# A change to a kernel

A Trainium2 kernel in raw Bass. Each change is traced through the code before it is run; then its result is given, and at the end why.

## The inputs

From the reference program:

~~~python
D_MODEL = 1024
BATCH = 1
SEQ = 1024
DEPTH = 1
CHUNK = 64
WINDOW = 128
WIN_CHUNKS = WINDOW // CHUNK
KEY_BLOCK = WIN_CHUNKS * CHUNK
HEAD_DIM = 64
ATTN_WIDTH = D_MODEL // 2
N_Q_HEADS = ATTN_WIDTH // HEAD_DIM
N_KV_HEADS = 2
Q_PER_KV = N_Q_HEADS // N_KV_HEADS
KV_WIDTH = N_KV_HEADS * HEAD_DIM
POOL_WIDTH = D_MODEL - ATTN_WIDTH
POOL_WINDOWS = (2, 4, 8, 16)
N_POOL_GROUPS = len(POOL_WINDOWS)
POOL_GROUP_DIM = POOL_WIDTH // N_POOL_GROUPS
IN_WIDTH = ATTN_WIDTH + 2 * KV_WIDTH + POOL_WIDTH
MIX_WIDTH = ATTN_WIDTH + POOL_WIDTH
D_FF = -(-8 * D_MODEL // (3 * 256)) * 256
N_BUCKETS = 32
MAX_DISTANCE = 128
EPS = 1e-6
NEG_INF = -1e30
N_MOD = 6
kernel_name = "hybrid_swa_sink_pool_block"
_drawn_inputs = setup_inputs
def setup_inputs(seed: int = 0) -> dict:
    key = jax.random.key(seed)
    ks = jax.random.split(key, 20)
    f32 = jnp.float32
    nrm = lambda k, shape, s: jax.random.normal(k, shape, f32) * s
    return {
        "x": nrm(ks[0], (BATCH, SEQ, D_MODEL), 1.0),
        "c": nrm(ks[1], (BATCH, D_MODEL), 1.0),
        "w_ada": nrm(ks[2], (DEPTH, D_MODEL, N_MOD * D_MODEL), 0.5 * D_MODEL ** -0.5),
        "b_ada": nrm(ks[3], (DEPTH, N_MOD * D_MODEL), 0.1),
        "norm1_gain": 1.0 + nrm(ks[4], (DEPTH, D_MODEL), 0.05),
        "w_in": nrm(ks[5], (DEPTH, D_MODEL, IN_WIDTH), D_MODEL ** -0.5),
        "q_gain": 1.0 + nrm(ks[6], (DEPTH, HEAD_DIM), 0.05),
        "k_gain": 1.0 + nrm(ks[7], (DEPTH, HEAD_DIM), 0.05),
        "attn_sinks": nrm(ks[8], (DEPTH, N_Q_HEADS), 0.5),
        "rel_bias_table": nrm(ks[9], (N_BUCKETS, N_Q_HEADS), 0.5),
        "w_pool": nrm(ks[10], (DEPTH, N_POOL_GROUPS, POOL_GROUP_DIM, POOL_GROUP_DIM), POOL_GROUP_DIM ** -0.5),
        "pool_scale": 1.0 + nrm(ks[11], (DEPTH, POOL_WIDTH), 0.1),
        "attn_out_gain": 1.0 + nrm(ks[12], (DEPTH, ATTN_WIDTH), 0.05),
        "pool_out_gain": 1.0 + nrm(ks[13], (DEPTH, POOL_WIDTH), 0.05),
        "w_out": nrm(ks[14], (DEPTH, MIX_WIDTH, D_MODEL), MIX_WIDTH ** -0.5),
        "norm2_gain": 1.0 + nrm(ks[15], (DEPTH, D_MODEL), 0.05),
        "w_gate": nrm(ks[16], (DEPTH, D_MODEL, D_FF), D_MODEL ** -0.5),
        "w_up": nrm(ks[17], (DEPTH, D_MODEL, D_FF), D_MODEL ** -0.5),
        "w_down": nrm(ks[18], (DEPTH, D_FF, D_MODEL), D_FF ** -0.5),
    }
def setup_inputs(seed=0):
    import zlib
    import numpy as np
    out = dict(_drawn_inputs(seed))
    spreads = {}
    factors = {'norm1_gain': 4.099,
     'q_gain': 8.0,
     'k_gain': 8.0,
     'attn_sinks': 8.0,
     'attn_out_gain': 5.202,
     'pool_out_gain': 5.202,
     'norm2_gain': 4.005}
    for name, (base, spread) in spreads.items():
        noise = np.random.default_rng([zlib.crc32(name.encode()), seed]).standard_normal(out[name].shape)
        drawn = base * np.exp(spread * noise) if base else spread * noise
        out[name] = __import__('jax').numpy.asarray(drawn.astype(out[name].dtype))
    for name, factor in factors.items():
        out[name] = (out[name] * factor).astype(out[name].dtype)
    return out
~~~

## The kernel

This version passes the check below. Parts that the changes do not touch are left out, as marked.

~~~python
import math
from contextlib import ExitStack
import numpy as np
import concourse.bass as bass
from concourse import mybir
ALU = mybir.AluOpType
ACT = mybir.ActivationFunctionType
AX = mybir.AxisListType
F32 = mybir.dt.float32
F32R = mybir.dt.float32r
P = 128
EPS = 1e-6
# ... lines 13 to 35 left out
def build_program(nc, x, c, w_ada, b_ada, norm1_gain, w_in, q_gain, k_gain, attn_sinks, rel_bias_table,
                  w_pool, pool_scale, attn_out_gain, pool_out_gain, w_out, norm2_gain, w_gate, w_up,
                  w_down, identity, onehot, inv_count, out):
    SEQ, D = x.shape[1], x.shape[2]
    NT = SEQ // P
    KT = D // P
# ... lines 42 to 50 left out
    HALF = 512
# ... lines 52 to 59 left out
    bs_dram = nc.dram_tensor("bs_scratch", (3, P, KT // 2, 2, 512), F32, kind="Internal").ap()
    with ExitStack() as ctx:
        def sb(name, shape, dt=F32, at=None):
            return (at or ctx).enter_context(nc.sbuf_tensor(name, shape, dt))
        def sem(name):
            return ctx.enter_context(nc.semaphore(name))
# ... lines 66 to 85 left out
        def place(name, shape, offset, dt=F32):
            return nc.alloc_sbuf_tensor_at(name, shape, dt, offset=offset)
# ... lines 88 to 93 left out
        KB = 1024
        BASE = nc.sbuf_base
# ... lines 96 to 98 left out
        GU = XIN + 32 * KB
# ... lines 100 to 129 left out
        psc_bc = pt_sb[:, 1]
        h_hi = place("h_hi", [P, KT, SEQ], BASE, F32R)
        m_raw = place("m_raw", [P, KT, SEQ], BASE + 32 * KB)
        h_lo = place("h_lo", [P, KT, SEQ], BASE + 32 * KB, F32R)
        wo_hi = place("wo_hi", [P, KT, D], BASE + 64 * KB, F32R)
        wo_raw = place("wo_raw", [P, KT, D], RAW)
        wo_lo = place("wo_lo", [P, KT, D], RAW, F32R)
        x1 = place("x1", [P, NT, D], XIN)
        xn2 = [place(f"xn2_{b}", [P, D], GU + 4 * b * KB) for b in range(4)]
        stg = [place(f"stg{b}", [P, 2, KT // 2, P], GU + (16 + 4 * b) * KB, F32R) for b in range(2)]
        tmp3 = g1bc[:, 0:HALF]
        g2_stage = place("g2_stage", [P, 3, D], GU + 24 * KB)
        g2_acc = place("g2_acc", [P, D], GU + 40 * KB)
        raw_w = [place("raw_g", [P, KT, 2 * P], GU + 24 * KB), place("raw_u", [P, KT, 2 * P], GU + 32 * KB)]
        ring = [[place(f"ring{m}{b}", [P, 2, KT // 2, P], (GU + (40 + 4 * m) * KB, BASE + (64 + 4 * m) * KB)[b], F32R)
                 for b in range(2)] for m in range(2)]
        s1 = [place(f"s1_{m}", [P, KT // 2, P], BASE + (72 + 2 * m) * KB) for m in range(2)]
# ... lines 147 to 152 stand in the diff
        silu_sb = g1bc[:, HALF:]
        act_hi = place("act_hi", [P, 2, SEQ], GU, F32R)
        act_lo = place("act_lo", [P, 2, SEQ], GU + 8 * KB, F32R)
        wd_hi = place("wd_hi", [P, 2, D], BASE + 104 * KB, F32R)
        wd_lo = place("wd_lo", [P, 2, D], GU + 16 * KB, F32R)
        raw_d = place("raw_d", [P, 2, D], BASE + 120 * KB)
        ps = ctx.enter_context(nc.psum_tensor("ps", [P, 8, HALF], F32))
        def bank(b):
            return ps[:, b, :]
# ... lines 162 to 167 left out
        KG = QG + 1
        NV = KG + 1
        SCALE1, SHIFT1, GATE1, SHIFT2, SCALE2, GATE2 = 1, 0, 2, 3, 4, 5
# ... lines 171 to 178 stand in the diff
        HALF0 = (0, 1, 3, 5)
        HALF1 = (2, 4, 6, 7)
        TILES = HALF0 + HALF1
# ... lines 182 to 192 stand in the diff
        NPROD = 7
        A11, A12, S2, S3, A22, S1, S4 = range(NPROD)
        GA, GB, GC = (0, 1), (2, 3), (4, 5)
        DB = (6, 7, 4, 5)
        const_in = sem("const_in")
# ... lines 198 to 210 left out
        g2_red_done = sem("g2_red_done")
# ... lines 212 to 231 left out
        wpl_done = sem("wpl_done")
# ... lines 233 to 266 left out
        mhi_done, mlo_done = sem("mhi_done"), sem("mlo_done")
        oa_chain, op_chain = sem("oa_chain"), sem("op_chain")
        x1a_done, x1_done = sem("x1a_done"), sem("x1_done")
        ss2_done, rs2_done, xn2_done = sem("ss2_done"), sem("rs2_done"), sem("xn2_done")
        x2T_done, h2_evac, h2hi_done, h2_done = sem("x2T_done"), sem("h2_evac"), sem("h2hi_done"), sem("h2_done")
# ... lines 272 to 277 stand in the diff
        wd_scaled, wd_hi_done, wd_lo_done = sem("wd_scaled"), sem("wd_hi_done"), sem("wd_lo_done")
        silu_done, gated_done, acthi_done, actlo_done = (sem("silu_done"), sem("gated_done"),
                                                         sem("acthi_done"), sem("actlo_done"))
# ... lines 281 to 292 left out
        def a_block(m, o):
            f, k = {A11: (0, 0), A12: (0, 1), A22: (1, 1)}[o]
# ... lines 295 to 297 left out
        def a_source(m, o):
            return {S1: s1, S2: s2, S3: s3, S4: s2}[o][m][:, :, :] if o in (S1, S2, S3, S4) else a_block(m, o)
        SUMS = ((S1, 0), (S3, 0), (S1, 1), (S3, 1), (S2, 0), (S2, 1), (S4, 0), (S4, 1))
        def summed(p, o, m):
            return 8 * p + SUMS.index((o, m)) + 1
        def prod(p, o, m):
            return 2 * NPROD * p + 2 * o + m + 1
        def slot_free(eng, p, o, m, first):
            if not first or o >= 2:
                eng.wait_ge(prod_done, prod(p, o, m) - 4)
        def t_source(t, w):
            xt, xs = xn2[XBUF[t]], xn2[XBUF[PARTNER[t]]]
# ... lines 310 to 317 stand in the diff
        @block.sync
        def _(sp):
            sp.dma_start(ident[:, :], identity).then_inc(c_in, 16)
            sp.dma_start(vrow[0:KT, :], c[0].rearrange("(r p) -> r p", p=P)).then_inc(c_in, 16)
            for v, mm in enumerate((SCALE1, SHIFT1)):
                for k in range(KT):
                    sp.dma_start(first_view(v, k), wa_d[k * P:(k + 1) * P, mm * D:(mm + 1) * D]).then_inc(ada_in[v][k], 16)
# ... lines 325 to 327 left out
            for n, (mm, k) in enumerate(pieces):
                if n >= RING:
                    sp.wait_ge(ada_used, n - RING + 1)
                sp.dma_start(piece_view(n), wa_d[k * P:(k + 1) * P, mm * D:(mm + 1) * D]).then_inc(stage_in[n % RING], 16)
# ... lines 332 to 337 left out
            def load_raw(p, m, first=False):
                if not first:
                    sp.wait_ge(a_sum, summed(p - 1, S4, m))
                sp.dma_start(raw_w[m][:, :, :], (wg_d, wu_d)[m][:, bass.ds(p * 2 * P, 2 * P)].rearrange(
# ... lines 342 to 350 stand in the diff
                if not first:
# ... lines 352 to 357 stand in the diff
                u = HALF1.index(t)
                for h in range(2):
                    sp.dma_start(bs_dram[STREAMED.index(w)][:, :, h, u * P:(u + 1) * P], stg[c % 2][:, h].bitcast(F32)
                                 ).then_inc(stg_out[c % 2], 16)
# ... lines 362 to 364 left out
            def load_mixed(t):
                sp.wait_ge(mixed_out, 16 * (t + 1))
                sp.dma_start(m_raw[:, :, tok(t)], mixed_dram[t].rearrange("p (k t) -> p k t", k=KT)
# ... lines 368 to 378 left out
            for k in range(KT):
                if k >= 3:
                    sp.wait_ge(g2_used, k - 2)
                sp.dma_start(g2_stage[:, k % 3, :], wa_d[k * P:(k + 1) * P, GATE2 * D:(GATE2 + 1) * D]
                             ).then_inc(stage_in[k % 3], 16)
            store_stage(2, T3)
            store_stage(2, T4)
            store_stage(2, B22)
            sp.wait_ge(g2_acc_done, 1)
            load_raw(0, 0, first=True)
            load_raw(0, 1, first=True)
            store_stage(4, T3)
# ... lines 391 to 423 stand in the diff
            for u, t in enumerate(TILES):
                sp.wait_ge(down_evac, 2 * NT * (NPAIR - 1) + 2 * (u + 1))
                sp.dma_start(out_d[t * P:(t + 1) * P, :], x1[:, t, :]).then_inc(out_sem, 16)
            sp.wait_ge(out_sem, 16 * NT)
        @block.scalar
        def _(act):
# ... lines 430 to 498 left out
            act.dma_start(invc[:, :, :], inv_count.partition_broadcast(P)).then_inc(const_in, 16)
            act.dma_start(wpl[:, :, :], w_pool[0].rearrange("g c d -> c g d")).then_inc(const_in, 16)
            act.dma_start(psc_bc, pool_scale[0].rearrange("(g d) -> g d", g=NP).partition_broadcast(P)
                          ).then_inc(const_in, 16)
            with nc.allow_non_contiguous_dma(reason="eight sinks"):
                for h in range(2):
                    act.dma_start(sinks[h * HD:(h + 1) * HD, :],
                                  attn_sinks[0].rearrange("(r h) -> h r", h=2)[h].partition_broadcast(HD)
                                  ).then_inc(const_in, 16)
# ... lines 508 to 531 left out
            def split_m(t):
                act.wait_ge(piece_in[t], 32)
                act.activation(h_hi[:, :, tok(t)], m_raw[:, :, tok(t)], ACT.Copy).then_inc(mhi_done, 1)
# ... lines 535 to 537 left out
            for it in range(NT + 2):
# ... lines 539 to 542 left out
                if it == 1:
                    act.dma_start(g1bc[:, :], b_ada[0, GATE1 * D:(GATE1 + 1) * D].partition_broadcast(P)).then_inc(gate_in, 16)
                    act.dma_start(g2bc[:, :], b_ada[0, GATE2 * D:(GATE2 + 1) * D].partition_broadcast(P)).then_inc(gate_in, 16)
# ... lines 546 to 635 left out
            def a_high(p, o, m, par, first=False):
                if o in (S1, S2, S3, S4):
                    act.wait_ge(a_sum, summed(p, o, m))
                else:
                    act.wait_ge(raw_in[m], 16 * p + 16)
                slot_free(act, p, o, m, first)
                act.activation(ring[m][(par + o) % 2][:, 0], a_source(m, o), ACT.Copy).then_inc(a_hi, 1)
            def copy_p1(p, m, first=False):
                act.wait_ge(prod_done, prod(p, A11, m))
                if not first:
                    act.wait_ge(actlo_done, 4 * p - 2)
                act.activation(p1s[m][:, :], bank(GA[m]), ACT.Copy).then_inc(p1_copied, 1)
            def silu_c11(p, first=False):
                act.wait_ge(prod_done, prod(p, A12, 0))
# ... lines 650 to 655 left out
            def act_high(src, q, n, p, number):
                act.wait_ge(gated_done, 4 * p + number)
                act.activation(act_hi[:, q, n * HALF:(n + 1) * HALF], src, ACT.Copy).then_inc(acthi_done, 1)
            def down_high(p, first=False):
                if not first:
                    act.wait_ge(down_chain, 2 * NT * p)
                for q in range(2):
                    act.wait_ge(wd_scaled, 2 * p + q + 1)
                    act.activation(wd_hi[:, q, :], raw_d[:, q, :], ACT.Copy).then_inc(wd_hi_done, 1)
            def h2_high(t):
                act.wait_ge(h2_evac, t + 1)
                act.activation(h_hi[:, :, tok(t)], xn2[XBUF[t]][:, :].rearrange("p (k t) -> p k t", k=KT),
                               ACT.Copy).then_inc(h2hi_done, 1)
            def h2_rows_act(t):
                act.wait_ge(x2T_done, t + 1)
                for k in range(KT // 2, KT):
                    last = act.activation(xn2[XBUF[t]][:, k * P:(k + 1) * P], ps[:, 5, (k % 4) * P:(k % 4 + 1) * P],
                                          ACT.Identity, scale=a2[:, k:k + 1], bias=mod_col[:, 3, k:k + 1])
                last.then_inc(t_rows, 1)
            def t_high(t, w):
                if w == B22:
# ... lines 677 to 683 stand in the diff
                act.activation(t_dest(t, w, 0), t_source(t, w), ACT.Copy).then_inc(t_hi, 1)
            def square_x1(t):
                act.wait_ge(x1_done, t + 1)
                if t in (4, 5):
                    act.wait_ge(t_lo, 5)
                if t in (6, 7):
                    act.wait_ge(t_lo, 10)
                act.activation(xn2[XBUF[t]][:, :], x1[:, t, :], ACT.Square, accum_out=ss2[:, t:t + 1]).then_inc(ss2_done, 1)
            def norm_x1(t):
                act.wait_ge(rs2_done, t + 1)
                act.activation(xn2[XBUF[t]][:, :], x1[:, t, :], ACT.Copy, scale=rs2[:, t:t + 1]).then_inc(xn2_done, 1)
# ... lines 695 to 731 stand in the diff
            a_high(0, S3, 1, 0, first=True)
            t_high(6, T4)
            t_high(7, T4)
            silu_c11(0, first=True)
            a_high(0, A22, 0, 0, first=True)
            a_high(0, A22, 1, 0, first=True)
            t_high(6, T1)
            t_high(7, T1)
            t_high(6, B22)
            t_high(7, B22)
            a_high(0, S1, 0, 0, first=True)
            a_high(0, S1, 1, 0, first=True)
            act_high(silu_sb, 0, 0, 0, 1)
            down_high(0, first=True)
            def second_half(p, par, last=False):
                a_high(p, S4, 0, par)
                silu_in_place(p1s, p, 5)
                a_high(p, S4, 1, par)
                act_high(p1s[1][:, :], 1, 0, p, 2)
                if not last:
                    a_high(p + 1, A11, 0, 1 - par)
                silu_in_place(u3s, p, 7)
                if not last:
                    a_high(p + 1, A11, 1, 1 - par)
                act_high(u3s[1][:, :], 1, 1, p, 3)
                if not last:
                    a_high(p + 1, A12, 0, 1 - par)
                silu_in_place(u2s, p, 9)
                if not last:
                    a_high(p + 1, A12, 1, 1 - par)
                act_high(u2s[1][:, :], 0, 1, p, 4)
            def first_half(p, par):
                copy_p1(p, 0)
                a_high(p, S2, 0, par)
                copy_p1(p, 1)
                a_high(p, S2, 1, par)
                a_high(p, S3, 0, par)
                silu_c11(p)
                a_high(p, S3, 1, par)
                a_high(p, A22, 0, par)
                a_high(p, A22, 1, par)
                a_high(p, S1, 0, par)
                a_high(p, S1, 1, par)
                act.wait_ge(down_chain, 2 * NT * (p - 1) + NT)
                act_high(silu_sb, 0, 0, p, 1)
                down_high(p)
            def pair_step(p, par, last=False):
# ... lines 779 to 784 stand in the diff
            pair_step(NPAIR - 2, 1)
            pair_step(NPAIR - 1, 0, last=True)
        @block.gpsimd
        def _(pool):
# ... lines 789 to 800 left out
            def rsqrt_mean(dst, mean, src, n, done):
                link(pool.tensor_scalar(mean, src, 1.0 / n, EPS, ALU.mult, ALU.add))
                pool.tensor_tensor(dst, mean, mhalf[:, 0:src.shape[-1]], ALU.pow).then_inc(done, 1)
            def rms_x(t):
                pool.wait_ge(ssx_done, t + 1)
                rsqrt_mean(rsx[:, t:t + 1], msx[:, t:t + 1], ssx[:, t:t + 1], D, rsx_done)
# ... lines 807 to 809 left out
            def m_low(t):
                pool.wait_ge(mhi_done, t + 1)
                pool.tensor_tensor(h_lo[:, :, tok(t)], m_raw[:, :, tok(t)], h_hi[:, :, tok(t)].bitcast(F32),
# ... lines 813 to 820 stand in the diff
                    b = a % 2
                    pool.wait_ge(pT_evac, a + 1)
# ... lines 823 to 832 left out
                if it == NT:
                    m_low(0)
# ... lines 835 to 840 stand in the diff
                    m_low(1)
                if 1 <= z:
                    rms_mix(z - 1)
            m_low(2)
            rms_mix(NT - 1)
# ... lines 846 to 853 stand in the diff
                    pool.tensor_tensor(raw_d[:, q, :], raw_d[:, q, :], g2bc[:, :], ALU.mult).then_inc(wd_scaled, 1)
            def low_down(p):
                for q in range(2):
                    pool.wait_ge(wd_hi_done, 2 * p + q + 1)
                    pool.tensor_tensor(wd_lo[:, q, :], raw_d[:, q, :], wd_hi[:, q, :].bitcast(F32),
# ... lines 859 to 866 stand in the diff
                low_down(p)
        @block.vector
        def _(dve):
# ... lines 870 to 877 left out
            dve.tensor_tensor(cact[:, 0, :], bank(3)[:, 0:KT], cact[:, 2, :], ALU.mult).then_inc(cact_done, 1)
            dve.wait_ge(cact_done, 1)
            def small_vectors():
                dve.wait_ge(vcol_ps, 1)
                link(dve.tensor_copy(vcol[:, 0:NV], bank(7)[:, 0:NV]))
                dve.tensor_scalar(vcol[:, QG:QG + 1], vcol[:, QG:QG + 1], HD ** -0.5, None, ALU.mult).then_inc(vcol_done, 1)
# ... lines 884 to 912 left out
            def fold_gate2(k):
                dve.wait_ge(stage_in[k % 3], 16 * (len(pieces) // RING + k // 3 + 1))
                if k == 0:
                    dve.tensor_scalar(g2_acc[:, :], g2_stage[:, 0, :], cact[:, 0, 0:1], None, ALU.mult).then_inc(g2_used, 1)
# ... lines 917 to 921 left out
            def take_gate2():
                dve.wait_ge(g2_red_done, 1)
# ... lines 924 to 945 left out
            def probs(a, ch):
# ... lines 947 to 949 left out
                dve.tensor_tensor(s_sb[:, ch], s_sb[:, ch], rden[:, ch, :].unsqueeze(2).broadcast_to([P, NPR, P]),
                                  ALU.mult).then_inc(prob_done, 1)
            def bias_tiles():
                dve.wait_ge(const_in, 16 * 5)
                dve.wait_ge(wpl_done, 1)
                dve.tensor_scalar(nsinks[:, :], sinks[:, :], -1.0, None, ALU.mult)
                dve.wait_ge(bias_in, 32)
                dve.tensor_copy(bias[:, 1, :, 0:CHUNK], bias[:, 0, :, CHUNK:P])
                dve.tensor_copy(bias[:, 1, :, CHUNK:P], bias[:, 0, :, 0:CHUNK])
                dve.tensor_copy(bias[:, 2, :, 0:CHUNK], bias[:, 0, :, CHUNK:P])
                dve.memset(bias[:, 2, :, CHUNK:P], NEG).then_inc(bias_done, 1)
                link(dve.memset(win_b[:, :, 0:1], 0.0))
            def scale_wo(it):
                for k in SCALED[it]:
                    dve.wait_ge(wo_in[k // 4], 16 * 4)
                    dve.scalar_tensor_tensor(out=wo_raw[:, k, :], in0=wo_raw[:, k, :], scalar=gmix[:, k:k + 1],
                                             in1=g1bc[:, :], op0=ALU.mult, op1=ALU.mult).then_inc(wo_scaled, 1)
            def wo_low(k):
                dve.wait_ge(wo_hi_done, k + 1)
                dve.tensor_tensor(wo_lo[:, k, :], wo_raw[:, k, :], wo_hi[:, k, :].bitcast(F32),
                                  ALU.subtract).then_inc(wo_lo_done, 1)
            def mixed_sum(t, part):
                if part == 0:
                    dve.wait_ge(rsm_done, t + 1)
                    dve.wait_ge(xres_in[t // 4], 16)
                    dve.wait_ge(oa_chain, t + 1)
# ... lines 976 to 990 left out
            def h_low(t):
# ... lines 992 to 994 left out
                dve.tensor_tensor(ht_lo[:, t % 2].rearrange("p k t -> p (k t)"), xn[:, t % 2, :],
                                  ht_hi[:, t % 2].rearrange("p k t -> p (k t)").bitcast(F32),
                                  ALU.subtract).then_inc(hlo_done, 1)
            def wi_low(j):
                dve.wait_ge(wi_hi_done, j + 1)
                dve.tensor_tensor(wi_lo[:, j, :], wi_raw[:, j, :], wi_hi[:, j, :].bitcast(F32),
                                  ALU.subtract).then_inc(wi_lo_done, 1)
            def h_low_first(half, high, done):
                dve.wait_ge(high, 1)
                ks = slice(half * KT // 2, (half + 1) * KT // 2)
                dve.tensor_tensor(ht_lo[:, 0, ks].rearrange("p k t -> p (k t)"), xn[:, 0, half * HALF:(half + 1) * HALF],
                                  ht_hi[:, 0, ks].rearrange("p k t -> p (k t)").bitcast(F32),
                                  ALU.subtract).then_inc(done, 1)
# ... lines 1008 to 1019 left out
            wi_low(4)
            wi_low(5)
# ... lines 1022 to 1028 stand in the diff
                    scale_wo(it)
                if it == NT:
                    wo_low(0)
# ... lines 1032 to 1063 left out
                if 0 <= a < NT:
# ... lines 1065 to 1068 left out
                    for g in range(NP):
                        w = (win_a if g % 2 == 0 else win_b)[:, g, HALO:]
                        if a == 0:
                            link(dve.tensor_tensor(mix_p[:, g, :], w, invc[:, g, :], ALU.mult))
                            last = dve.tensor_tensor(mix_p[:, g, :], mix_p[:, g, :], e[:, g, HALO:], ALU.subtract)
                        else:
                            last = dve.scalar_tensor_tensor(out=mix_p[:, g, :], in0=w, scalar=1.0 / WINDOWS[g],
                                                            in1=e[:, g, HALO:], op0=ALU.mult, op1=ALU.subtract)
# ... lines 1077 to 1086 left out
                if it < NT:
# ... lines 1088 to 1091 left out
                    kv = qkv[:, QW:QW + NKV * HD].rearrange("p (h d) -> p h d", d=HD)
                    dve.tensor_tensor(qn[:, :, :], qv, rs_qk[:, 0:NQ].unsqueeze(2).broadcast_to([P, NQ, HD]), ALU.mult)
                    for d in range(2):
# ... lines 1095 to 1100 stand in the diff
                    link(dve.tensor_tensor(s[:, :, 0:2, :], s[:, :, 0:2, :], s[:, :, 2:4, :], ALU.add))
                    if z >= 1:
                        dve.wait_ge(ssm_ps, z)
# ... lines 1104 to 1108 left out
                if it < NT:
                    for n in range(sum(FOLDS[:it]), sum(FOLDS[:it + 1])):
# ... lines 1111 to 1116 left out
            def h2_rows(t):
                dve.wait_ge(x2T_done, t + 1)
                count = KT // 2 if t in HALF1 else KT
                for k in range(count):
                    if t in HALF1 and k == count - 1:
                        dve.wait_ge(t_rows, HALF1.index(t) + 1)
                    last = dve.tensor_scalar(xn2[XBUF[t]][:, k * P:(k + 1) * P], ps[:, 4 + k // 4, (k % 4) * P:(k % 4 + 1) * P],
                                             a2[:, k:k + 1], mod_col[:, 3, k:k + 1], ALU.mult, ALU.add)
                last.then_inc(h2_evac, 1)
            def h2_low(t):
                dve.wait_ge(h2hi_done, HALF0.index(t) + 1)
                dve.tensor_tensor(h_lo[:, :, tok(t)], xn2[XBUF[t]][:, :].rearrange("p (k t) -> p k t", k=KT),
                                  h_hi[:, :, tok(t)].bitcast(F32), ALU.subtract).then_inc(h2_done, 1)
            def t_sums(t):
                xt, xs = xn2[XBUF[t]], xn2[XBUF[PARTNER[t]]]
                n = 4 * HALF1.index(t)
                lo, up = slice(0, HALF), slice(HALF, D)
                dve.wait_ge(h2_evac, t + 1)
                dve.tensor_tensor(tmp3, xt[:, up], xt[:, lo], ALU.subtract).then_inc(t_sum, 1)
                dve.wait_ge(t_sum, n + 1)
# ... lines 1137 to 1143 stand in the diff
                dve.tensor_tensor(t_dest(t, w, 1), t_source(t, w), t_dest(t, w, 0).bitcast(F32), ALU.subtract
                                  ).then_inc(t_lo, 1)
            def a_low(p, o, m, par):
                dve.wait_ge(a_hi, prod(p, o, m))
                r = ring[m][(par + o) % 2]
                dve.tensor_tensor(r[:, 1], a_source(m, o), r[:, 0].bitcast(F32), ALU.subtract).then_inc(a_lo, 1)
            def a_sum13(p, m, first=False):
                dve.wait_ge(raw_in[m], 16 * p + 16)
                if not first:
                    dve.wait_ge(a_lo, prod(p - 1, S1, m))
                dve.tensor_tensor(s1[m][:, :, :], a21(m), a_block(m, A22), ALU.add).then_inc(a_sum, 1)
                dve.tensor_tensor(s3[m][:, :, :], a_block(m, A11), a21(m), ALU.subtract).then_inc(a_sum, 1)
            def a_sum2(p, m, first=False):
                dve.wait_ge(a_sum, summed(p, S1, m))
                if not first:
                    dve.wait_ge(a_lo, prod(p - 1, S4, m))
                dve.tensor_tensor(s2[m][:, :, :], s1[m][:, :, :], a_block(m, A11), ALU.subtract).then_inc(a_sum, 1)
            def a_sum4(p, m):
                dve.wait_ge(a_lo, prod(p, A22, m))
                dve.tensor_tensor(s2[m][:, :, :], a_block(m, A12), s2[m][:, :, :], ALU.subtract).then_inc(a_sum, 1)
            def take_sum(dst, src, m, banks, p, o):
                dve.wait_ge(prod_done, prod(p, o, m))
                dve.tensor_tensor(dst[m][:, :], src[m][:, :], bank(banks[m]), ALU.add).then_inc(taken, 1)
            def gate(dst, silu, up, p, number):
                dve.wait_ge(silu_done, 4 * p + number)
                dve.tensor_tensor(dst, silu, up, ALU.mult).then_inc(gated_done, 1)
            def act_low(src, q, n, p, number):
                dve.wait_ge(acthi_done, 4 * p + number)
                cols = slice(n * HALF, (n + 1) * HALF)
                dve.tensor_tensor(act_lo[:, q, cols], src, act_hi[:, q, cols].bitcast(F32), ALU.subtract
                                  ).then_inc(actlo_done, 1)
            def add_down(p, j):
                u, n = j // NH, j % NH
# ... lines 1177 to 1220 stand in the diff
            t_low(7, T4)
            dve.wait_ge(p1_copied, 1)
            take_sum(u2s, p1s, 0, GB, 0, S2)
            a_low(0, A22, 0, 0)
            dve.wait_ge(p1_copied, 2)
            take_sum(u2s, p1s, 1, GB, 0, S2)
            a_low(0, A22, 1, 0)
            a_sum4(0, 0)
            a_sum4(0, 1)
            t_low(6, T1)
            t_low(7, T1)
            take_sum(u3s, p1s, 0, GB, 0, S3)
            t_low(6, B22)
            t_low(7, B22)
            take_sum(u3s, p1s, 1, GB, 0, S3)
            a_low(0, S1, 0, 0)
            a_low(0, S1, 1, 0)
            gate(silu_sb, silu_sb, bank(GA[1]), 0, 1)
            act_low(silu_sb, 0, 0, 0, 1)
            a_sum13(1, 0)
            a_sum13(1, 1)
# ... lines 1242 to 1306 left out
        def _(pe):
            def mm3(dst, s_hi, s_lo, m_hi, m_lo, start, stop, onto=False):
                pe.matmul(dst, s_hi, m_hi, start=start, stop=False, skip_group_check=onto)
                pe.matmul(dst, s_hi, m_lo, start=False, stop=False, skip_group_check=onto)
                return pe.matmul(dst, s_lo, m_hi, start=False, stop=stop, skip_group_check=onto)
# ... lines 1312 to 1404 left out
            def pool_linear(t):
                pe.wait_ge(mixp_done, t + 1)
                pe.wait_ge(pT_evac, t + 1)
                pe.wait_ge(wpl_done, 1)
# ... lines 1409 to 1419 left out
            def out_chain(t, part):
# ... lines 1421 to 1426 left out
                last.then_inc((oa_chain, op_chain)[part], 1)
            for it in range(NT + 2):
                a, z = it - 1, it - 2
                if it == NT + 1:
                    keep_busy(12)
                    pe.wait_ge(mlo_done, 1)
# ... lines 1433 to 1461 left out
                if it == NT + 1:
                    pe.wait_ge(mlo_done, 2)
# ... lines 1464 to 1522 left out
            for t in range(1, NT):
                if t + 1 < NT:
                    pe.wait_ge(mlo_done, t + 2)
# ... lines 1526 to 1533 left out
                if t == NT - 3:
                    pe.wait_ge(g2_acc_done, 1)
                    for n in range(NH):
                        last = pe.matmul(bank(6 + n), ones[:, :], g2_acc[:, n * HALF:(n + 1) * HALF], start=True, stop=True)
                    last.then_inc(g2_red_done, 1)
            def product(p, o, m, par, dst, start, tokens, k0):
                pe.wait_ge(a_lo, prod(p, o, m))
                r = ring[m][(par + o) % 2]
                for k in range(KT // 2):
# ... lines 1543 to 1557 stand in the diff
            def products_a(p, par, first=False):
                for m in range(2):
# ... lines 1560 to 1564 left out
                    product(p, A11, m, par, GA, True, FIRST, 0)
                if first:
                    transpose_x2(NT - 1)
                for m in range(2):
                    pe.wait_ge(p1_copied, 2 * p + m + 1)
                    product(p, A12, m, par, GA, False, FIRST, KT // 2)
            def products_b(p, par, first=False):
                for m in range(2):
                    if first:
                        pe.wait_ge(t_lo, T_ORDER.index((7, T2)) + 1)
                        pe.wait_ge(x1_done, NT)
# ... lines 1576 to 1588 stand in the diff
                    pe.wait_ge(down_evac, NT * NH * p)
                for m in range(2):
                    product(p, S1, m, par, GC, True, SECOND, 0)
                for m in range(2):
                    pe.wait_ge(taken, 10 * p + 7 + m)
                    stream_product(p, S4, m, par, GC, False, 2)
            def down(p):
                pe.wait_ge(wd_lo_done, 2 * p + 2)
                for j in range(NT * NH):
# ... lines 1598 to 1604 left out
                    for q in range(2):
                        rows = slice(u * P, (u + 1) * P)
                        col = slice(n * HALF, (n + 1) * HALF)
                        last = mm3(bank(DB[j % 4]), act_hi[:, q, rows], act_lo[:, q, rows],
# ... lines 1609 to 1638 left out
~~~

## The check

Each version is built for the chip and then run in the instruction-level simulator with its race detector on. The run must end, and the outputs must be finite and agree with the reference within bounds. A version can fail by a data race, a semaphore race, a deadlock, NaN or inf, wrong values, a read of memory that it has not written, or a refusal by the build. The simulator fills memory that was never written with NaN and refuses most reads of bytes that still belong to an earlier tile. The race detector takes semaphore waits and drains, with what follows from them, as order. Queue order serves between TensorE's matmuls and transposes, except in the row-tile case below; on another engine it does not order a compute instruction's write after an earlier compute instruction's read, whatever the distance. It also counts as data races, when nothing orders them, two engines on one PSUM bank and 32-partition quadrant, reads included; two matmuls from different row tiles of one tiling mode into one bank and quadrant; and two Pool instructions in which different Q7 cores both read or both write the same 16 partitions, the cores being counted from each operand's start partition. A wait on an engine's compute instruction covers its earlier compute instructions. Most reads of SBUF or PSUM bytes last written under another tensor's name are refused, padding included.

## Change 1, to the kernel above

~~~diff
--- before.py
+++ after.py
@@ -147,6 +147,7 @@
         s2 = [place(f"s2_{m}", [P, KT // 2, P], BASE + (76 + 2 * m) * KB) for m in range(2)]
         s3 = [place(f"s3_{m}", [P, KT // 2, P], BASE + (96 + 2 * m) * KB) for m in range(2)]
         bs = place("bs", [P, KT // 2, 2, HALF], BASE + 80 * KB, F32R)
+        bs2 = [place(f"bs2_{h}", [P, KT // 2, HALF], BASE + (104 + 16 * h) * KB, F32R) for h in range(2)]
         p1s = [place(f"p1s_{m}", [P, HALF], BASE + (100 + 2 * m) * KB) for m in range(2)]
         u2s = [place(f"u2s_{m}", [P, HALF], BASE + (112 + 2 * m) * KB) for m in range(2)]
         u3s = [place(f"u3s_{m}", [P, HALF], BASE + (116 + 2 * m) * KB) for m in range(2)]
@@ -171,8 +172,8 @@
         BG = (GATE1, SCALE2, SHIFT2)
         ADA = (SCALE1, SHIFT1, *BG, GATE2)
         pieces = [(mm, k) for mm in BG for k in range(KT)]
-        FOLDS = (3, 5, 5, 5, 5, 1, 0, 0)
-        SCALED = ((), (), (), (), (), (0, 1, 2), (3, 4, 5), (6, 7))
+        FOLDS = (4, 4, 4, 4, 4, 4, 0, 0)
+        SCALED = ((), (), (), (), (), (), (0, 1, 2, 3, 4), (5, 6, 7))
         DVE_FIRST = ((0, 2, 4, 6, 7), tuple(range(KT)))
         SUMMED = {2: GATE1, 4: SCALE2, 6: SHIFT2}
         assert sum(FOLDS) == len(BG) * KT
@@ -182,11 +183,12 @@
         PARTNER = dict(zip(HALF1, HALF0))
         XBUF = (0, 1, 2, 3, 0, 2, 1, 0)
         T3, T2, T4, T1, B22 = "T3", "T2", "T4", "T1", "B22"
-        T_ORDER = [(t, w) for t in (2, 4) for w in (T3, T4, B22, T2, T1)] + [
+        T_ORDER = [(t, w) for t in (2, 4) for w in (T3, T4, T2, T1, B22)] + [
             (6, T3), (6, T2), (7, T2), (7, T3), (6, T4), (7, T4), (6, T1), (7, T1), (6, B22), (7, B22)]
         STREAMED = (T3, T4, B22)
-        STG_ORDER = [x for x in T_ORDER if x[1] in STREAMED]
+        STG_ORDER = [x for x in T_ORDER if x[1] == B22 or x[1] in STREAMED and x[0] < 6]
         FOLD2 = {1: (0, 1), 2: (2, 3, 4), 4: (5, 6, 7)}
+        assert len(STG_ORDER) == 8
         def tok(t):
             u = TILES.index(t)
             return slice(u * P, (u + 1) * P)
@@ -272,6 +274,7 @@
         raw_in, rd_in = (sem("rg_in"), sem("ru_in")), sem("rd_in")
         t_rows, t_sum, t_hi, t_lo = sem("t_rows"), sem("t_sum"), sem("t_hi"), sem("t_lo")
         stg_out = [sem(f"stg_out{b}") for b in range(2)]
+        t_back, t_out = sem("t_back"), sem("t_out")
         bs_in, bs_used = sem("bs_in"), sem("bs_used")
         a_sum, a_hi, a_lo = sem("a_sum"), sem("a_hi"), sem("a_lo")
         prod_done, p1_copied, taken = sem("prod_done"), sem("p1_copied"), sem("taken")
@@ -310,8 +313,13 @@
             v = {T3: tmp3, T1: xt[:, 0:HALF], B22: xt[:, HALF:], T2: xs[:, 0:HALF], T4: xs[:, HALF:]}[w]
             return v.rearrange("p (k t) -> p k t", k=KT // 2)
         def t_dest(t, w, low):
-            if w in STREAMED:
+            if (t, w) in STG_ORDER:
                 return stg[STG_ORDER.index((t, w)) % 2][:, low]
+            cols = slice(HALF1.index(t) * P, (HALF1.index(t) + 1) * P)
+            if w == T3:
+                return bs[:, :, low, cols]
+            if w == T4:
+                return bs2[low][:, :, cols]
             k = slice(0, KT // 2) if w == T1 else slice(KT // 2, KT)
             return (h_lo if low else h_hi)[:, k, tok(t)]
         block = ctx.enter_context(nc.Block())
@@ -342,9 +350,11 @@
                     "(k p) n -> p k n", p=P)).then_inc(raw_in[m], 16)
             def load_stream(p, n, first=False):
                 for k in range(KT // 2):
-                    if not first and k < KT // 2 - 1:
-                        sp.wait_ge(bs_used, (KT // 2 - 1) * (3 * p + n - 1) + k + 1)
-                    elif not first:
+                    if k < KT // 2 - 1:
+                        sp.wait_ge(bs_used, (KT // 2 - 1) * (3 * p + n - 2) + k + 1)
+                    elif first:
+                        sp.wait_ge(prod_done, prod(0, S3, 1))
+                    else:
                         sp.wait_ge(prod_done, (prod(p, S4, 1) - 2 * NPROD, prod(p, S3, 1), prod(p, A22, 1))[n])
                     sp.dma_start(bs[:, k].bitcast(F32), bs_dram[n][:, k]).then_inc(bs_in, 16)
             def load_down(p, first=False):
@@ -352,6 +362,12 @@
                     sp.wait_ge(wd_lo_done, 2 * p)
                 sp.dma_start(raw_d[:, :, :], wd_d[bass.ds(p * 2 * P, 2 * P), :].rearrange("(q p) n -> p q n", p=P)
                              ).then_inc(rd_in, 16)
+            def store_direct(t, w):
+                sp.wait_ge(t_lo, T_ORDER.index((t, w)) + 1)
+                u = HALF1.index(t)
+                for h in range(2):
+                    sp.dma_start(bs_dram[STREAMED.index(w)][:, :, h, u * P:(u + 1) * P], t_dest(t, w, h).bitcast(F32)
+                                 ).then_inc(t_out, 16)
             def store_stage(t, w):
                 c = STG_ORDER.index((t, w))
                 sp.wait_ge(t_lo, T_ORDER.index((t, w)) + 1)
@@ -391,33 +407,33 @@
             store_stage(4, T4)
             store_stage(4, B22)
             sp.wait_ge(op_chain, NT)
-            load_down(0, first=True)
-            store_stage(6, T3)
-            store_stage(7, T3)
-            store_stage(6, T4)
+            sp.wait_ge(stg_out[0], 32 * 3)
+            sp.wait_ge(stg_out[1], 32 * 3)
+            sp.dma_start(bs[:, :, :, 0:2 * P].bitcast(F32), bs_dram[0][:, :, :, 0:2 * P]).then_inc(t_back, 16)
+            for h in range(2):
+                sp.dma_start(bs2[h][:, :, 0:2 * P].bitcast(F32), bs_dram[1][:, :, h, 0:2 * P]).then_inc(t_back, 16)
+            store_direct(6, T3)
+            store_direct(7, T3)
+            store_direct(6, T4)
+            store_direct(7, T4)
+            load_raw(1, 0)
+            load_raw(1, 1)
+            store_stage(6, B22)
+            store_stage(7, B22)
+            sp.wait_ge(t_out, 32 * 4)
             sp.wait_ge(stg_out[0], 32 * 4)
             sp.wait_ge(stg_out[1], 32 * 4)
-            load_stream(0, 0, first=True)
-            store_stage(7, T4)
-            load_raw(1, 0)
-            load_raw(1, 1)
-            sp.wait_ge(stg_out[1], 32 * 5)
-            load_stream(0, 1)
-            store_stage(6, B22)
-            store_stage(7, B22)
-            sp.wait_ge(stg_out[0], 32 * 6)
-            sp.wait_ge(stg_out[1], 32 * 6)
-            load_stream(0, 2)
-            load_down(1)
+            load_stream(0, 2, first=True)
+            sp.wait_ge(prod_done, prod(0, A22, 1))
+            load_down(0, first=True)
             def pair_loads(p, last=False):
                 load_stream(p, 0)
+                load_down(p)
                 if not last:
                     load_raw(p + 1, 0)
                     load_raw(p + 1, 1)
                 load_stream(p, 1)
                 load_stream(p, 2)
-                if not last:
-                    load_down(p + 1)
             with sp.Fori(1, NPAIR - 1) as p:
                 pair_loads(p)
             pair_loads(NPAIR - 1, last=True)
@@ -677,7 +693,7 @@
                     act.wait_ge(t_rows, HALF1.index(t) + 1)
                 else:
                     act.wait_ge(t_sum, 4 * HALF1.index(t) + (T3, T1, T2, T4).index(w) + 1)
-                if w in STREAMED:
+                if (t, w) in STG_ORDER:
                     c = STG_ORDER.index((t, w))
                     if c >= 2:
                         act.wait_ge(stg_out[c % 2], 32 * (c // 2))
@@ -695,37 +711,38 @@
             split_m(2)
             evac_ssm(NT - 1)
             for t in range(NT - 1):
+                if t - 1 in HALF1:
+                    h2_rows_act(t - 1)
                 square_x1(t)
                 if t - 1 in HALF0:
                     h2_high(t - 1)
-                if t - 1 in HALF1:
-                    h2_rows_act(t - 1)
                 if t + 3 < NT:
                     split_m(t + 3)
-                if t == 6:
-                    act.wait_ge(g2_red_done, 1)
-                    a_high(0, A11, 0, 0, first=True)
-                    a_high(0, A11, 1, 0, first=True)
                 norm_x1(t)
                 if t - 1 in HALF1:
                     t_high(t - 1, T3)
                     t_high(t - 1, T4)
-                    t_high(t - 1, B22)
                     t_high(t - 1, T2)
                     t_high(t - 1, T1)
-            act.wait_ge(oa_chain, NT)
-            a_high(0, A12, 0, 0, first=True)
-            a_high(0, A12, 1, 0, first=True)
+                    t_high(t - 1, B22)
+                if t == 5:
+                    act.wait_ge(g2_red_done, 1)
+                    a_high(0, A11, 0, 0, first=True)
+                    a_high(0, A11, 1, 0, first=True)
+                    act.wait_ge(oa_chain, NT)
+                    a_high(0, A12, 0, 0, first=True)
+                    a_high(0, A12, 1, 0, first=True)
+            h2_rows_act(6)
             square_x1(7)
-            h2_rows_act(6)
+            act.wait_ge(t_back, 16 * 3)
+            t_high(6, T3)
             copy_p1(0, 0, first=True)
+            a_high(0, S2, 0, 0, first=True)
             norm_x1(7)
-            t_high(6, T3)
+            copy_p1(0, 1, first=True)
+            h2_rows_act(7)
             t_high(6, T2)
-            a_high(0, S2, 0, 0, first=True)
-            copy_p1(0, 1, first=True)
             a_high(0, S2, 1, 0, first=True)
-            h2_rows_act(7)
             t_high(7, T2)
             t_high(7, T3)
             a_high(0, S3, 0, 0, first=True)
@@ -779,6 +796,7 @@
                 first_half(p, par)
                 second_half(p, par, last)
             second_half(0, 0)
+            down_high(0, first=True)
             with act.Fori(0, (NPAIR - 3) // 2) as j:
                 pair_step(2 * j + 1, 1)
                 pair_step(2 * j + 2, 0)
@@ -813,8 +831,6 @@
                                    ALU.subtract).then_inc(mlo_done, 1)
             rms_x(0)
             rms_x(1)
-            pool.wait_ge(const_in, 16 * 5)
-            pool.tensor_tensor(wpl[:, :, :], wpl[:, :, :], psc_bc, ALU.mult).then_inc(wpl_done, 1)
             for it in range(NT + 2):
                 a, z = it - 1, it - 2
                 if 0 <= a < NT:
@@ -835,6 +851,9 @@
                 if it < NT:
                     pool.wait_ge(ssqk_done, it + 1)
                     rsqrt_mean(rs_qk[:, :], ms_qk[:, :], ss_qk[:, :], HD, rsqk_done)
+                if it == 0:
+                    pool.wait_ge(const_in, 16 * 5)
+                    pool.tensor_tensor(wpl[:, :, :], wpl[:, :, :], psc_bc, ALU.mult).then_inc(wpl_done, 1)
                 if it + 2 < NT:
                     rms_x(it + 2)
                 if it == NT:
@@ -846,8 +865,6 @@
             for t in range(NT):
                 pool.wait_ge(ss2_done, t + 1)
                 rsqrt_mean(rs2[:, t:t + 1], ms2[:, t:t + 1], ss2[:, t:t + 1], D, rs2_done)
-                if t + 3 < NT:
-                    m_low(t + 3)
             def scale_down(p):
                 pool.wait_ge(rd_in, 16 * p + 16)
                 for q in range(2):
@@ -859,8 +876,8 @@
                                       ALU.subtract).then_inc(wd_lo_done, 1)
             pool.wait_ge(g2_done, 1)
             scale_down(0)
-            pool.wait_ge(stg_out[0], 32 * 6)
-            pool.wait_ge(stg_out[1], 32 * 6)
+            pool.wait_ge(stg_out[0], 32 * 4)
+            pool.wait_ge(stg_out[1], 32 * 4)
             low_down(0)
             with pool.Fori(1, NPAIR) as p:
                 scale_down(p)
@@ -1022,7 +1039,6 @@
             wi_low(6)
             wi_low(7)
             h_low(1)
-            bias_tiles()
             for it in range(NT + 2):
                 a, z = it - 1, it - 2
                 if it == NT - 1:
@@ -1095,6 +1111,8 @@
                         last = dve.tensor_tensor(kn[:, :, d, :], kv,
                                                  rs_qk[:, NQ:].unsqueeze(2).broadcast_to([P, NKV, HD]), ALU.mult)
                     last.then_inc(qkn_done, 1)
+                if it == 0:
+                    bias_tiles()
                 if 0 <= z:
                     dve.wait_ge(sqm_done, z + 1)
                     s = sq_m[:, :, :].rearrange("p (g k) t -> p g k t", g=2)
@@ -1137,7 +1155,10 @@
                 dve.tensor_tensor(xt[:, lo], xt[:, lo], xs[:, lo], ALU.subtract).then_inc(t_sum, 1)
                 dve.wait_ge(t_sum, n + 2)
                 dve.tensor_tensor(xs[:, lo], xt[:, up], xt[:, lo], ALU.subtract).then_inc(t_sum, 1)
-                dve.wait_ge(t_sum, n + 3)
+            def t_sum4(t):
+                xs = xn2[XBUF[PARTNER[t]]]
+                lo, up = slice(0, HALF), slice(HALF, D)
+                dve.wait_ge(t_sum, 4 * HALF1.index(t) + 3)
                 dve.tensor_tensor(xs[:, up], xs[:, up], xs[:, lo], ALU.subtract).then_inc(t_sum, 1)
             def t_low(t, w):
                 dve.wait_ge(t_hi, T_ORDER.index((t, w)) + 1)
@@ -1177,44 +1198,54 @@
                 dve.wait_ge(down_chain, NT * NH * p + j + 1)
                 xt = x1[:, TILES[u], n * HALF:(n + 1) * HALF]
                 dve.tensor_tensor(xt, xt, bank(DB[j % 4]), ALU.add).then_inc(down_evac, 1)
+            def m_low(t):
+                dve.wait_ge(mhi_done, t + 1)
+                dve.tensor_tensor(h_lo[:, :, tok(t)], m_raw[:, :, tok(t)], h_hi[:, :, tok(t)].bitcast(F32),
+                                  ALU.subtract).then_inc(mlo_done, 1)
             mixed_sum(0, 1)
             for t in range(1, NT):
                 if t + 1 < NT:
                     mixed_sum(t + 1, 0)
+                if t == NT - 2:
+                    a_low(0, A11, 0, 0)
+                    a_low(0, A11, 1, 0)
+                    dve.wait_ge(oa_chain, NT)
+                    a_low(0, A12, 0, 0)
+                    a_low(0, A12, 1, 0)
+                    a_sum13(0, 0, first=True)
+                    a_sum13(0, 1, first=True)
                 mixed_sum(t, 1)
+                if t + 2 < NT:
+                    m_low(t + 2)
                 if t < NT - 1:
                     h2_rows(t - 1)
+                    if t == NT - 2:
+                        a_sum2(0, 0, first=True)
                     if t - 1 in HALF0:
                         h2_low(t - 1)
                     else:
                         t_sums(t - 1)
+                        t_sum4(t - 1)
                         t_low(t - 1, T3)
                         t_low(t - 1, T4)
-                        t_low(t - 1, B22)
                         t_low(t - 1, T2)
                         t_low(t - 1, T1)
+                        t_low(t - 1, B22)
                     for k in FOLD2.get(t, ()):
                         fold_gate2(k)
-                if t == NT - 2:
-                    a_low(0, A11, 0, 0)
-                    a_low(0, A11, 1, 0)
-                    dve.wait_ge(oa_chain, NT)
-                    a_sum13(0, 0, first=True)
-                    a_sum13(0, 1, first=True)
-                    a_sum2(0, 0, first=True)
-                    a_sum2(0, 1, first=True)
-                    a_low(0, A12, 0, 0)
-                    a_low(0, A12, 1, 0)
+            a_sum2(0, 1, first=True)
             h2_rows(6)
             t_sums(6)
+            t_sum4(6)
             t_low(6, T3)
-            t_low(6, T2)
             a_low(0, S2, 0, 0)
-            a_low(0, S2, 1, 0)
             h2_rows(7)
             t_sums(7)
+            t_low(6, T2)
+            a_low(0, S2, 1, 0)
             t_low(7, T2)
             t_low(7, T3)
+            t_sum4(7)
             a_low(0, S3, 0, 0)
             a_low(0, S3, 1, 0)
             t_low(6, T4)
@@ -1543,15 +1574,16 @@
                     last = mm3(bank(dst[m]), r[:, 0, k, :], r[:, 1, k, :], h_hi[:, k0 + k, tokens], h_lo[:, k0 + k, tokens],
                                start and k == 0, k == KT // 2 - 1, not start)
                 last.then_inc(prod_done, 1)
-            def stream_product(p, o, m, par, dst, start, n):
+            def stream_product(p, o, m, par, dst, start, n, direct=None):
                 pe.wait_ge(a_lo, prod(p, o, m))
-                if m == 0:
-                    pe.wait_ge(bs_in, 64 * (3 * p + n + 1))
+                if m == 0 and not direct:
+                    pe.wait_ge(bs_in, 64 * (3 * p + n - 1))
                 r = ring[m][(par + o) % 2]
                 for k in range(KT // 2):
-                    last = mm3(bank(dst[m]), r[:, 0, k, :], r[:, 1, k, :], bs[:, k, 0, :], bs[:, k, 1, :],
+                    b_hi, b_lo = (bs2[0][:, k, :], bs2[1][:, k, :]) if direct == T4 else (bs[:, k, 0, :], bs[:, k, 1, :])
+                    last = mm3(bank(dst[m]), r[:, 0, k, :], r[:, 1, k, :], b_hi, b_lo,
                                start and k == 0, k == KT // 2 - 1, not start)
-                    if m == 1 and k < KT // 2 - 1:
+                    if m == 1 and k < KT // 2 - 1 and direct != T4:
                         last.then_inc(bs_used, 1)
                 last.then_inc(prod_done, 1)
             FIRST, SECOND = slice(0, HALF), slice(HALF, SEQ)
@@ -1576,13 +1608,18 @@
                     else:
                         pe.wait_ge(taken, 10 * p - 5 + m)
                     product(p, S2, m, par, GB, True, SECOND, KT // 2)
+                if first:
+                    pe.wait_ge(t_back, 16 * 3)
+                    pe.wait_ge(t_lo, T_ORDER.index((7, T3)) + 1)
                 for m in range(2):
                     pe.wait_ge(taken, 10 * p + 1 + m)
-                    stream_product(p, S3, m, par, GB, False, 0)
+                    stream_product(p, S3, m, par, GB, False, 0, T3 if first else None)
             def products_c(p, par, first=False):
+                if first:
+                    pe.wait_ge(t_lo, T_ORDER.index((7, T4)) + 1)
                 for m in range(2):
                     pe.wait_ge(taken, 10 * p + 3 + m)
-                    stream_product(p, A22, m, par, GB, False, 1)
+                    stream_product(p, A22, m, par, GB, False, 1, T4 if first else None)
                 if first:
                     pe.wait_ge(t_lo, T_ORDER.index((7, T1)) + 1)
                 else:
~~~

### Trace

1. Inventory, in diff order.
 - `bs2[h]` placed at BASE+104 and +120 KB.
 - `FOLDS`, `SCALED`, `T_ORDER` and `STG_ORDER` changed.
 - `t_back` and `t_out` added; `t_dest` sends T3/T4 of tiles 6, 7 into `bs`/`bs2`.
 - `load_stream` thresholds lowered by one stream; `store_direct` added; the SP tail reordered and `load_down(0)` delayed.
 - ACT: `h2_rows_act` moved earlier, `a_high` A11/A12 moved to t=5, the tail reordered, one `down_high(0, first=True)` added after `second_half(0, 0)`.
 - Pool: the `wpl` multiply moved, `m_low(3..7)` removed, `stg_out` waits now 32*4.
 - DVE: `bias_tiles` moved, `t_sum4` split off, `m_low(3..7)` added, the tail reordered.
 - PE: `stream_product` gains `direct`, with new `t_back` and `t_lo` waits.

2. `bs2` space. `[P, 4, 512]` of 4 bytes is 8 KB: h=0 covers 104 to 112, exactly `wd_hi`; h=1 covers 120 to 128, exactly `raw_d`. Its neighbours `p1s` (100 to 104), `u2s` (112 to 116) and `u3s` (116 to 120) do not touch it. The first `raw_d` write is `load_down(0)`, behind `prod_done >= prod(0, A22, 1)` = 10. PE is the last engine to compute on `bs2`, in A22, and SP's stores out of it are behind `t_out` 128, so the two waits close the overlap.

3. Folds. 4*6 = 24 = 3*8. `SUMMED` at 2, 4, 6 finds 8, 16, 24 folds finished. `SCALED` covers 0 to 4 and 5 to 7. Counts agree.

4. Staging. `STG_ORDER` holds T3, T4, B22 of tiles 2 and 4, then (6,B22), (7,B22): eight entries, four per buffer. 32*3 before `t_back` covers the first six; 32*4 covers all. Columns 0:256 of `bs`/`bs2` come from DRAM, 256:512 directly from ACT and DVE. ACT waits `t_back` 48 before `t_high(6, T3)`. SP waits `op_chain` NT first, so the `wo_hi` bytes under `bs` are finished. PE waits `t_back` and `t_lo` for (7,T3), then (7,T4).

5. Stream counts. `load_stream(0, 2, first=True)` waits `bs_used` 1, 2, 3, supplied by direct S3 with m=1, then `prod_done` 8. `bs_in` for S4 of p=0 is 64*(0+2-1) = 64, one stream. For p=1, n=0 it is 128 on PE, while SP waits `bs_used` 3*(3-2)+k+1 = 4 to 6 (direct A22 adds none, S4 adds three). These fit together.

6. `mlo_done` now has two producers. Can DVE's tile 3 stand in for Pool's tile 2? DVE reaches `m_low(3)` after `mixed_sum(2, 0)`, which waits `oa_chain` 3. PE's printed wait at t=1 is `mlo_done` 3; the chain body is omitted, but the printed order supports part 0 of tile 2 lying behind it. No fault is shown.

7. Small vectors. `wpl_done` comes in Pool iteration 0 after `ssqk_done` 1; DVE's `bias_tiles` comes after its `qkn` work in the same iteration. The Pool increment does not need `bias_done`, so no cycle appears.

8. `t_sums(7)` now precedes `t_low(6, T2)`. It writes `tmp3`, `xn2[0]` and `xn2[2]`; T2 of tile 6 sits in `xn2[3]`. The earlier `tmp3` reader `t_low(6, T3)` is covered by the `h2_evac` wait in `t_sums(7)`, which follows `h2_rows(7)`, and its own wait implies the ACT read. `t_sum4(7)` makes `t_sum` 16 before T4 is wanted. No overlap.

9. ACT t=5 waits `g2_red_done` and `oa_chain` 8. DVE folds the last gate piece at t=4, and m tiles are split through 7 at t=4. DVE's own `oa_chain` wait at t=6 follows `mixed_sum(7, 0)`, which already needs 8. Nothing printed turns back to ACT t=6.

10. The added `down_high(0, first=True)`. Is the old call removed? The ACT tail still prints `act_high(silu_sb, 0, 0, 0, 1)` then `down_high(0, first=True)` then `def second_half`. No minus line covers it, and the region between the hunks at 695 and 779 is printed fully; the header offset stays +17. Hence two calls exist.

11. Can the first call hang? It needs `wd_scaled` 1 and 2, thus `rd_in` 16, thus SP past prod(0, A22, 1) and `t_out` 128. ACT has already issued A22, S1 and all `t_high` calls; DVE's takes and lows do not need ACT's second half. It completes, `wd_hi_done` is 2, and Pool's `low_down(0)` brings `wd_lo_done` to 2.

12. The second call follows `act_high(u2s[1], 0, 1, 0, 4)`. Its waits are `wd_scaled >= 1` and `>= 2`, already met, and `first=True` drops the `down_chain` wait. It writes `wd_hi[:, q, :]` again. PE's `down(0)` waits `wd_lo_done >= 2` and its activations, and its `mm3` uses the down weights. The last token groups need the activations finished just before this call. Pool's `low_down(0)` also reads `wd_hi`, nothing orders that read before the rewrite, and equal bytes do not remove the conflict.

13. The same call reads `raw_d`. SP's `load_down(1)` waits only `wd_lo_done >= 2`, met from the first call, so its DMA write into `raw_d` has no order against ACT's second read. Pool's `scale_down(1)` write has none either.

14. Counts after it: `wd_hi_done` reaches 4 with pair 0 data only. Pool's `low_down(1)` waits 3 and 4, so it may read `wd_hi` before `down_high(1)` writes pair 1, and while ACT does write it. Every later pair is two increments early. All increments come from ACT in order, so the visible fault is unordered memory access; wrong low halves would be a later result.

15. Weighing: placement, streams and direct stores hold. The duplicate call removes all order on `wd_hi` and `raw_d` on every schedule, and the detector should meet it in pair 0 or 1, before any output comparison. The expected failure is a data race.

Verdict before the run: it fails with a data race (chance of passing: 4 in 100).

### Result

The version failed with a data race.

~~~text
RaceCondition: Single-core race (core 0)
READ(raw_d_133) without proper synchronization with prior op WRITE(raw_d_133) that updates rd_in to 32, but this READ only waited on rd_in >= 16. The prior op is SDMA packets on HWDGE queue of SP (qSPDynamicHW) engines 0,1,2,3,4,5,6,7,8,9,10,11,12,13,14,15 (#116 on engine 0).
Prior Instruction I-354 :  SP DMACopy out=[dt.float32@raw_d_133_set:[[2048, 128], [1024, 2], [1, 1024]], R64[SP_bcreg0_lo:SP_bcreg0_hi]] in=[dt.float32@in_w_down_set:R[SP_tmp_352][[1024, 128], [131072, 2], [1, 1024]], R64[SP_bcreg0_lo:SP_bcreg0_hi]] queue=qSPDynamicHW mode=Copy oob_is_err=True cce_op=AluOpType.bypass single_packet=False ant_dge_precooked=True  update:S[rd_in]+=16
Current Instruction I-1291 : ACT Activation wait:S[wd_scaled]>=1 out=[dt.float32r@wd_hi_131_set:[[2048, 128], [1, 1024]]] in=[dt.float32@raw_d_133_set:[[2048, 128], [1, 1024]], 0, 1, 0] func=ActivationFunctionType.Copy  update:S[wd_hi_done]++1
~~~

## Trying a fix

Step 13 found this. The ACT read of `raw_d` at `wd_scaled >= 1` belongs to the second `down_high(0, first=True)`; it is ordered only after `rd_in` 16, while the SP copy that takes `rd_in` to 32 is `load_down(1)`. Drop the early call, which the added one replaces.

~~~diff
--- before.py
+++ after.py
@@ -760,5 +760,4 @@
             a_high(0, S1, 1, 0, first=True)
             act_high(silu_sb, 0, 0, 0, 1)
-            down_high(0, first=True)
             def second_half(p, par, last=False):
                 a_high(p, S4, 0, par)
~~~

Pair 0 now adds two to `wd_hi_done`. Pool's `low_down(0)` needs both, so `wd_lo_done` 2 orders PE's `down(0)` and SP's `load_down(1)` after ACT's reads and writes. The remaining call stands before `first_half(1)`, whose `down_chain` wait needs `down(0)`. `second_half(0, 0)` needs `raw_in` 32 and products of pair 0, likely not `down(0)`. The risks are a cycle through left-out PE order and a later fault in the changed loads or in the two producers of `mlo_done`. Chance of passing: 86 in 100.

The patched version passed the check.

The run confirms that one `down_high(0, first=True)` suffices: no cycle or later fault showed, which also answers the forecast's guess about left-out PE order ("likely not `down(0)`"), in the simulator only, as the patched version was not run on a chip. The patch cures the fault and adds no wait. It gives up only the early position of the call, which the change meant to leave, and no other printed place needs mending.

## Why change 1 failed

The case turns on the rule in the check: a read must be ordered with a conflicting write by waits or drains, or by what follows from them, and waits already met by an earlier refill add nothing. Before the change, one call's two `wd_hi_done` increments led through `wd_lo_done` 2 to `load_down(1)`.

A chip would be exposed too: the Trainium skill's overview says that engines run in parallel and synchronise only through semaphores. Chip run: not run.

The trace in hindsight. The forecast before the first run was right. Steps 10 and 13 decided it.

Step 13 names the wait inside `load_down(1)`. On SP, `load_stream(1, 0)` comes first and waits `bs_used` 4, 5, 6 and `prod_done` 14, and none of these covers the second read either. Step 14 is false in "with pair 0 data only": the reported read came after the DMA of pair 1 into `raw_d`, so the two extra increments need not carry pair 0 data.

Step 15 is false in "removes all order on `wd_hi` and `raw_d`": `down_high(1)` still waits `down_chain` 16 and `wd_scaled` 3 and 4.

The conflict on `wd_hi` in step 12 and the early `low_down(1)` in step 14 were not reported; they are likely, and the patched version has no second call to cause them. Steps 6 and 12 leaned on left-out PE lines. The passing run settles the doubts on `mlo_done`, streams and direct stores for the simulator.

To carry over. When a change moves a helper call that increments a counted semaphore, check that the old call is gone. A duplicate with already met waits re-reads a buffer that its own first completion released, and shifts every later count.
